# A change to a kernel

A Trainium2 kernel in Tile for eight cores. Each change is traced through the code before it is run; then its result is given, and at the end why.

## The inputs

From the reference program:

~~~python
D_MODEL = 1024
BATCH = 1
SEQ = 1024
DEPTH = 2
CHUNK = 64
Q_BLOCK = 128
HEAD_DIM = 64
ROPE_THETA = 10000.0
EPS = 1e-6
N_HEADS_TOTAL = D_MODEL // HEAD_DIM
SB_HEADS = N_HEADS_TOTAL // 4
SB_WIDTH = SB_HEADS * HEAD_DIM
SW_HEADS = N_HEADS_TOTAL // 2
SW_KV_HEADS = SW_HEADS // 4
SW_WINDOW = 128
SW_WINDOW_CHUNKS = SW_WINDOW // CHUNK
SW_WIDTH = SW_HEADS * HEAD_DIM
ML_HEADS = N_HEADS_TOTAL // 4
ML_NOPE = HEAD_DIM
ML_ROPE = HEAD_DIM // 2
ML_V = HEAD_DIM
ML_Q_RANK = D_MODEL // 4
ML_KV_RANK = D_MODEL // 8
ML_WIDTH = ML_HEADS * ML_V
MIX_WIDTH = SB_WIDTH + SW_WIDTH + ML_WIDTH
D_FF = 4 * D_MODEL
IN_SB = 3 * SB_WIDTH
IN_SW = SW_WIDTH + 2 * SW_KV_HEADS * HEAD_DIM
IN_ML = ML_Q_RANK + ML_KV_RANK + ML_ROPE
IN_WIDTH = IN_SB + IN_SW + IN_ML
kernel_name = "hybrid_stickbreak_swa_mla_block"
_drawn_inputs = setup_float32
def setup_float32(seed: int = 0) -> dict:
    key = jax.random.key(0)
    ks = jax.random.split(key, 16)
    def nrm(k, shape, scale):
        return jax.random.normal(k, shape, jnp.float32) * scale
    def gain(k, shape):
        return 1.0 + 0.02 * jax.random.normal(k, shape, jnp.float32)
    return {
        "x": nrm(ks[0], (BATCH, SEQ, D_MODEL), 1.0),
        "attn_norm": gain(ks[1], (DEPTH, D_MODEL)),
        "w_in": nrm(ks[2], (DEPTH, D_MODEL, IN_WIDTH), D_MODEL ** -0.5),
        "mla_q_norm": gain(ks[3], (DEPTH, ML_Q_RANK)),
        "mla_kv_norm": gain(ks[4], (DEPTH, ML_KV_RANK)),
        "w_mla_uq": nrm(ks[5], (DEPTH, ML_Q_RANK, ML_HEADS * (ML_NOPE + ML_ROPE)), ML_Q_RANK ** -0.5),
        "w_mla_ukv": nrm(ks[6], (DEPTH, ML_KV_RANK, ML_HEADS * (ML_NOPE + ML_V)), ML_KV_RANK ** -0.5),
        "sink_logits": nrm(ks[7], (DEPTH, SW_HEADS), 0.5),
        "group_norm": gain(ks[8], (DEPTH, MIX_WIDTH)),
        "w_out": nrm(ks[9], (DEPTH, MIX_WIDTH, D_MODEL), MIX_WIDTH ** -0.5),
        "mlp_norm": gain(ks[10], (DEPTH, D_MODEL)),
        "w_mlp_in": nrm(ks[11], (DEPTH, D_MODEL, D_FF), D_MODEL ** -0.5),
        "w_mlp_out": nrm(ks[12], (DEPTH, D_FF, D_MODEL), D_FF ** -0.5),
        "final_norm": gain(ks[13], (D_MODEL,)),
    }
def setup_float32(seed=0):
    import zlib
    import numpy as np
    out = dict(_drawn_inputs(seed))
    spreads = {}
    factors = {'mla_q_norm': 8.0,
     'mla_kv_norm': 4.655,
     'sink_logits': 8.0,
     'group_norm': 3.171,
     'mlp_norm': 3.036,
     'final_norm': 2.711}
    for name, (base, spread) in spreads.items():
        noise = np.random.default_rng([zlib.crc32(name.encode()), seed]).standard_normal(out[name].shape)
        drawn = base * np.exp(spread * noise) if base else spread * noise
        out[name] = __import__('jax').numpy.asarray(drawn.astype(out[name].dtype))
    for name, factor in factors.items():
        out[name] = (out[name] * factor).astype(out[name].dtype)
    return out
def setup_inputs():
    return {k: jnp.asarray(v).astype(jnp.bfloat16) for k, v in setup_float32(0).items()}
~~~

## The kernel

This version passes the check below. Parts that the changes do not touch are left out, as marked.

~~~python
import numpy as np
import ml_dtypes
import concourse.bass as bass
from concourse import mybir
BF = mybir.dt.bfloat16
F32 = mybir.dt.float32
HF = mybir.dt.float16
AF = mybir.ActivationFunctionType
OP = mybir.AluOpType
AX = mybir.AxisListType
EPS = 1e-6
ALL = ("core_a", "core_b", "hbm")
GROUPS = [list(range(8))]
NEG = -30000.0
L = 2
# ... lines 16 to 22 left out
def _const_tables():
# ... lines 24 to 27 left out
    ones = np.ones((128, 128))
# ... lines 29 to 40 left out
    common = np.concatenate([ident, negtri, negones, ones, ones / 128, ones / 256, ones / 512, ones / 1024, perm128, permml], axis=1)
    half = []
    for h in range(2):
# ... lines 44 to 47 left out
        kc = np.arange(256)[None, :] // 64
        lim = np.where(row < 64, h, 2 + h)
        ml = np.where(kc <= lim, 0.0, NEG)
        half.append(np.concatenate([sb, ml], axis=1))
    half = np.stack(half).reshape(256, 320)
# ... lines 53 to 60 left out
    cml = np.concatenate([np.ones((64, 1024)), c, c, np.zeros((32, 1024))])
    sml = np.concatenate([np.zeros((64, 1024)), s, s, np.zeros((32, 1024))])
    rope = np.stack([csw, ssw, cml, sml], axis=1)
    rope = rope.reshape(128, 4, 8, 128).transpose(2, 0, 1, 3).reshape(8 * 128, 512)
    return common, half, rope
def kernel(tc, ins, outs):
    nc = tc.nc
    bf = ml_dtypes.bfloat16
    common_np, half_np, rope_np = _const_tables()
# ... lines 70 to 76 stand in the diff
            tc.psum_pool(name="ps", bufs=1) as pp:
        def bank(b, shape=(128, 512), dt=F32, name="bank"):
            return pp.tile(list(shape), dt, tag=f"b{b}", name=name)
# ... lines 80 to 116 stand in the diff
            return i
        SY = mybir.DependencyInfo(mybir.DependencyClass.Sync, mybir.DependencyReason.DATA)
        def load(out, in_, src=None):
            d = nc.sync.dma_start(out=out, in_=in_)
            if src is not None:
                tc.add_manual_dep(d.ins, src.ins.name, SY, reason="prefetch order")
        def alloc_in():
            l = len(Wml)
            Wml.append(wp.tile([128, 8, 416], BF, tag="wml", name=f"wml{l}"))
            Wsb.append(wp.tile([128, 8, 768], BF, tag="wsb", name=f"wsb{l}"))
# ... lines 127 to 163 stand in the diff
        for k in range(8):
            T.transpose(xps[:, k, :], x_tok[:, 128 * k:128 * k + 128], identb[:])
        X = []
        for p, (c, n) in enumerate(PIECES):
            X.append(ap.tile([128, 8, n], F32, tag=f"x{p}", name=f"x{p}"))
            (V.tensor_copy if p % 2 == 0 else S.copy)(X[p][:], xps[:, :, c:c + n])
        gps = bank(0, (128, 64), F32, "gps")
# ... lines 171 to 186 stand in the diff
        def rsqrt_eps(out, ms):
            n = int(np.prod(out.shape[1:]))
            lg = tp.tile([128, 256], F32, tag="lg", name="lg")
            view = lg[:, 0:n]
            if len(out.shape) == 3:
                view = view.rearrange("p (a b) -> p a b", b=128)
            act_exp(view, ms, AF.Ln, bias=epst[:])
            act_exp(out, view, AF.Exp, scale=-0.5)
        def a2a(pairs, stream, pattern="R p S f -> S p R f", rep=None):
# ... lines 196 to 204 left out
        o1024b = cp.tile([128, 128], BF, name="o1024b")
        V.tensor_copy(o1024b[:], o1024)
        def scaled(src, col, n, name):
            t = tp2.tile([128, 8, n], F32, tag="xgn", name=name)
            V.tensor_tensor(t[:], src, gains[:, col:col + 8].unsqueeze(2).to_broadcast([128, 8, n]), OP.mult)
            return t
        def piece_rstd(x, p, n, b, name):
            sq = tp2.tile([128, 8, n], BF, tag="sqp", name="sqp_" + name)
            S.activation(sq[:], x[:], AF.Square)
            ps = bank(b, (128, 128), F32, "ms_" + name)
            for k in range(8):
                T.matmul(ps[:, 0:n], o1024, sq[:, k, :], start=(k == 0), stop=(k == 7))
            rs = tp2.tile([128, 2, n], F32, tag="rs", name="rs_" + name)
            act_exp(rs[:, 0, :], ps[:, 0:n], AF.Ln, bias=epst[:])
            act_exp(rs[:, 1, :], rs[:, 0, :], AF.Exp, scale=-0.5)
            return rs[:, 1, :]
        class Proj:
            def __init__(self, l):
                self.l = l
                self.h = []
                self.s_ml = ap.tile([96, 8, 128], HF, tag="s_ml", name="s_ml")
                self.s_mlq = ap.tile([96, 8, 64], HF, tag="s_mlq", name="s_mlq")
                self.s_vml = ap.tile([128, 8, 64], HF, tag="s_vml", name="s_vml")
                self.s_sb = ap.tile([64, 8, 192], HF, tag="s_sb", name="s_sb")
# ... lines 229 to 234 stand in the diff
                c, n = PIECES[ps[0]][0], sum(PIECES[p][1] for p in ps)
                hT = ap.tile([128, 8, n], HF, tag=f"hT{ps[0]}_{n}", name=f"hT{ps[0]}")
                self.h.append((c, n, hT))
                for p in ps:
                    pc, pn = PIECES[p]
# ... lines 240 to 250 stand in the diff
                for k in range(8):
                    T.matmul(self.lat[64:96, 3, c:c + n], Wml[l][:, k, 384:416], hT[:, k, :], start=(k == 0), stop=(k == 7))
# ... lines 253 to 271 stand in the diff
                S.activation(sql[:], lat[:, 0:3, :], AF.Square)
# ... lines 273 to 282 stand in the diff
                T.matmul(lms[:, 1, :], o128, sql[:, 2, :], start=True, stop=True)
                lr = tp.tile([128, 2, 128], F32, tag="lr", name="lr")
                rsqrt_eps(lr[:], lms[:])
                self.cT = cT = tp.tile([128, 3, 128], HF, tag="cT", name="cT")
                for m, gc, li in ((0, 48 + 2 * l, 0), (1, 49 + 2 * l, 0), (2, 52 + l, 1)):
                    V.scalar_tensor_tensor(cT[:, m, :], lat[:, m, :], gains[:, gc:gc + 1], lr[:, li, :], OP.mult, OP.mult)
            def send_sb(self):
                sbp, sbv = self.sbp, self.sbv
                sview = self.s_sb[:].rearrange("p (t q h) f -> p t q h f", t=2, q=2)
                for par in range(2):
                    r0 = 64 * par
                    S.copy(sview[:, :, par, :, 128:192], sbp[r0:r0 + 64, 0:2, :].rearrange("p t (h f) -> p t h f", h=2))
                    for hh in range(2):
                        V.tensor_copy(sview[:, :, par, hh, 0:128], sbp[r0:r0 + 64, 2:4, :])
                vv = self.s_vsb[:].rearrange("p (j h) f -> p j h f", h=2)
                for hh in range(2):
                    S.copy(vv[:, :, hh, :], sbv[:].rearrange("p (j f) -> p j f", f=64))
                r_sb = ap.tile([64, 8, 192], HF, tag="r_sb", name="r_sb")
                r_vsb = ap.tile([128, 8, 64], HF, tag="r_vsb", name="r_vsb")
                a2a([(r_sb[:], self.s_sb[:]), (r_vsb[:], self.s_vsb[:])], "sb")
                return r_sb, r_vsb
            def up(self):
                l, cT = self.l, self.cT
                qml = bank(3, (128, 4, 128), F32, "qml")
                for j in range(4):
                    for k in range(2):
                        T.matmul(qml[0:96, j, :], Wuq[l][:, k, 96 * j:96 * j + 96], cT[:, k, :], start=(k == 0), stop=(k == 1))
                kml = bank(4, (128, 4, 128), F32, "kml")
                for j in range(4):
                    T.matmul(kml[0:64, j, :], Wukv[l][:, 128 * j:128 * j + 64], cT[:, 2, :], start=True, stop=True)
                vml = bank(5, (128, 256), F32, "vml")
                T.matmul(vml[:].rearrange("p (j f) -> p j f", f=64), cT[:, 2, :], Wukv[l][:].rearrange("p (j f) -> p j f", f=128)[:, :, 64:128], start=True, stop=True)
                self.qml, self.kml, self.vml = qml, kml, vml
            def send_ml(self):
# ... lines 317 to 336 left out
                r_ml = ap.tile([96, 8, 128], HF, tag="r_ml", name="r_ml")
                r_mlq = ap.tile([96, 8, 64], HF, tag="r_mlq", name="r_mlq")
                r_vml = ap.tile([128, 8, 64], HF, tag="r_vml", name="r_vml")
                a2a([(r_ml[:], s_ml[:]), (r_mlq[:], s_mlq[:]), (r_vml[:], s_vml[:])], "ml")
                return r_ml, r_mlq, r_vml
            def send_sw(self):
                swq, swkv, s_sw, s_vsw = self.swq, self.swkv, self.s_sw, self.s_vsw
                wa = tp.tile([128, 5, 128], HF, tag="wa", name="wa")
                wb = tp.tile([128, 5, 128], HF, tag="wb", name="wb")
                for dst, ti in ((wa, 0), (wb, 1)):
                    V.tensor_tensor(dst[:, 0:4, :], swq[:], rope[:, ti:ti + 1, :].to_broadcast([128, 4, 128]), OP.mult)
                for dst, ti in ((wa, 0), (wb, 1)):
                    V.tensor_tensor(dst[:, 4, :], swkv[:, 0, :], rope[:, ti, :], OP.mult)
                wview = s_sw[:].rearrange("p (t q) f -> p t q f", q=2)
                for g in range(2):
                    S.copy(s_vsw[:, 4 * g:4 * g + 4, :], swkv[:, 1, 64 * g:64 * g + 64].unsqueeze(1).to_broadcast([128, 4, 64]))
                qrots = [bank(b, (128, 4, 128), F32, "qrot") for b in (7, 6)]
                krot = bank(0, (128, 2, 128), F32, "krot")
                for par in range(2):
# ... lines 356 to 358 left out
                    S.copy(wview[:, :, par, 0:128], qrots[par][0:64])
                for par in range(2):
                    c0 = 64 * par
                    T.matmul(krot[0:64, par, :], ident[:, c0:c0 + 64], wa[:, 4, :], start=True, stop=False)
                    T.matmul(krot[0:64, par, :], perm128[:, c0:c0 + 64], wb[:, 4, :], start=False, stop=True)
                for g in range(2):
                    V.tensor_copy(s_sw[:, 4 * g:4 * g + 4, 128:256], krot[0:64, g:g + 1, :].to_broadcast([64, 4, 128]))
                r_sw = ap.tile([64, 8, 256], HF, tag="r_sw", name="r_sw")
                r_vsw = ap.tile([128, 8, 64], HF, tag="r_vsw", name="r_vsw")
# ... lines 368 to 384 stand in the diff
            zv = [zb[b_][:, o_:o_ + 64 * (8 - kb)] for kb, (b_, o_) in enumerate(offs)]
            for kb in (1, 7, 2, 6, 3, 5, 4, 0):
                z = zv[kb]
                T.matmul(z.rearrange("p (r f) -> p r f", f=64), r_sb[:, kb, 0:128], r_sb[:, kb:8, 128:192], start=(kb < 5), stop=False, skip_group_check=True)
                T.matmul(z[:, 0:64], ident, sbmask, start=False, stop=True, skip_group_check=True)
            spw = ap.tile([128, 2, 8, 512], HF, tag="ys", name="spw")
            sp, wt = spw[:, 0], spw[:, 1]
            sps_i = []
            for kb in (7, 6, 5, 4, 3, 2, 1, 0):
                n = 64 * (8 - kb)
                sps_i.append(S.activation(sp[:, kb, 512 - n:512], zv[kb], AF.Softplus, scale=0.125))
            pre = S.preload_act_table_set("natural_log_exp_and_others")
            for i_ in sps_i:
# ... lines 398 to 406 stand in the diff
            G.tensor_copy(vwin[64:128, 1:8, :], r_vsw[64:128, 0:7, :])
            smx = [tp.tile([128, 4], F32, tag=f"smx{i}", name="smx") for i in range(2)]
            ssum = [tp.tile([128, 3, 4], F32, tag=f"ssum{i}", name="ssum") for i in range(2)]
            sub = [tp.tile([128, 4, 128], F32, tag=f"sub{i}", name="sub") for i in range(2)]
            pwn = [tp.tile([128, 4, 128], HF, tag=f"pwn{i}", name="pwn") for i in range(2)]
            ptw = [tp.tile([128, 4, 128], HF, tag=f"ptw{i}", name="ptw") for i in range(2)]
            o_sw = ap.tile([64, 8, 128], HF, tag="o_sw", name="o_sw")
            def sw_scores(i):
                swb = bank(6 + i, (128, 4, 128), F32, f"sw{i}")
                for r in range(4 * i, 4 * i + 4):
                    sc = swb[:, r % 4, :]
                    T.matmul(sc[64:128, :], r_sw[:, r, 64:128], r_sw[:, r, 128:256], start=True, stop=True, skip_group_check=True)
                    T.matmul(sc[0:64, 0:64], r_sw[:, r, 0:64], r_sw[:, r, 128:192], start=True, stop=True, skip_group_check=True)
                    if r > 0:
                        T.matmul(sc[0:64, 64:128], r_sw[:, r, 0:64], r_sw[:, r - 1, 192:256], start=True, stop=True, skip_group_check=True)
                    else:
                        V.memset(sc[0:64, 64:128], NEG)
                V.reduce_max(smx[i][:], swb[:], axis=AX.X)
                V.tensor_scalar(smx[i][:], smx[i][:], sink8[:, l:l + 1], None, OP.max)
                V.tensor_tensor(sub[i][:], swb[:], smx[i][:].unsqueeze(2).to_broadcast([128, 4, 128]), OP.subtract)
            def sw_exp(i):
                act_exp(sub[i][:], sub[i][:], AF.Exp, scale=0.125)
                act_exp(ssum[i][:, 1], smx[i][:], AF.Exp, bias=sinkb[:, l:l + 1], scale=-0.125)
                V.reduce_sum(ssum[i][:, 0], sub[i][:], axis=AX.X)
                V.tensor_tensor(ssum[i][:, 0], ssum[i][:, 0], ssum[i][:, 1], OP.add)
                V.reciprocal(ssum[i][:, 2], ssum[i][:, 0])
                V.tensor_tensor(pwn[i][:], sub[i][:], ssum[i][:, 2].unsqueeze(2).to_broadcast([128, 4, 128]), OP.mult)
            def sw_out(i):
                twb = bank(6 + i, (128, 4, 128), HF, "twb")
# ... lines 436 to 438 left out
                osw = bank(6 + i, (128, 4, 128), F32, f"osw{i}")
                for r in range(4 * i, 4 * i + 4):
                    oc = osw[0:64, r % 4, :]
                    T.matmul(oc[:, 64:128], r_vsw[:, r, :], ptw[i][:, r % 4, 64:128], start=True, stop=True, skip_group_check=True)
                    T.matmul(oc[:, 0:64], vwin[:, r, :], ptw[i][:, r % 4, 0:64], start=True, stop=True, skip_group_check=True)
                S.copy(o_sw[:, 4 * i:4 * i + 4, :], osw[0:64])
            pt = ap.tile([128, 8, 512], HF, tag="hm", name="pt")
            msc = 96.0 ** -0.5
            SBANK = ((5,), (3,), (2, 1), (0, 4))
            def ml_scores(i):
                ncol = 256 * (i + 1)
                halves = [(c, min(512, ncol - c)) for c in range(0, ncol, 512)]
                sbk = [bank(b, name=f"s{i}") for b in SBANK[i]]
                mx = tp2.tile([128, 4], F32, tag="mx", name="mx")
                for hi, (c, n) in enumerate(halves):
                    last = c + n == ncol
                    T.matmul(sbk[hi][:, 0:n].rearrange("p (b f) -> p b f", f=128), r_mlq[:, 2 * i:2 * i + 2, :].rearrange("p r f -> p (r f)"), r_ml[:, c // 128:(c + n) // 128, 0:128], start=True, stop=not last, skip_group_check=True)
                    if last:
                        T.matmul(sbk[hi][:, n - 256:n], ident, mlmask, start=False, stop=True, skip_group_check=True)
                    V.reduce_max(mx[:, hi:hi + 1], sbk[hi][:, 0:n], axis=AX.X)
                if len(halves) == 2:
                    V.tensor_tensor(mx[:, 0:1], mx[:, 0:1], mx[:, 1:2], OP.max)
                V.tensor_scalar(mx[:, 2:3], mx[:, 0:1], -msc, None, OP.mult)
                return ncol, halves, sbk, mx
            def ml_probs(i, st):
                ncol, halves, sbk, mx = st
# ... lines 465 to 471 stand in the diff
                V.tensor_scalar(pe[:, 0:ncol], pe[:, 0:ncol], sm[:, 2:3], None, OP.mult)
                tb = bank(SBANK[i][0], (128, 8, 128), HF, "tb")
                nb = ncol // 128
# ... lines 475 to 480 stand in the diff
                    nn = 64 * (8 - kk)
                    T.matmul(zv[kb][:, n - nn:n], negones, sp[:, kk, 512 - nn:512], start=False, stop=False, skip_group_check=True)
                T.matmul(zv[kb], negtri, sp[:, kb, 512 - n:512], start=False, stop=True, skip_group_check=True)
                return act_exp(wt[:, kb, 512 - n:512], zv[kb], AF.Exp, scale=0.125)
# ... lines 485 to 518 stand in the diff
            sw_out(0)
            osb = bank(4, name="osb")
            for kb in range(8):
# ... lines 522 to 528 stand in the diff
            st1 = ml_scores(1)
            st2 = ml_scores(2)
# ... lines 531 to 543 stand in the diff
                T.matmul(oml[0:64, c:512], r_vml[:, kb, :], pt[:, kb, c:512], start=(kb == 0), stop=(kb == 7), skip_group_check=True)
# ... lines 545 to 551 stand in the diff
            hxa = ap.tile([128, 4, 8, 8, 32], BF, tag="ys", name="hxa")
# ... lines 553 to 567 stand in the diff
            def mlp_norm():
                sq = tp.tile([128, 8, 128], BF, tag="sq", name="sq_mlp")
                for p, (c, n) in enumerate(PIECES):
                    S.activation(sq[:, :, c:c + n], x1[p][:], AF.Square)
                ms2 = bank(5, (128, 128), F32, "ms2")
                for k in range(8):
                    T.matmul(ms2[:], o1024, sq[:, k, :], start=(k == 0), stop=(k == 7))
                lg2 = tp.tile([128, 256], F32, tag="lg", name="lg2")
                act_exp(lg2[:, 0:128], ms2[:], AF.Ln, bias=epst[:])
                act_exp(r2[:], lg2[:, 0:128], AF.Exp, scale=-1.0)
            def mlp_in(p):
                c, n = PIECES[p]
                nt = 8 * n
                hm = ap.tile([128, 4, nt], BF, tag=f"hm{p % 2}", name="hm")
                for m in range(4):
                    hp = bank(m % 2, name="hp")
                    for k in range(8):
# ... lines 585 to 591 stand in the diff
                nt = 8 * n
                ys = ysa[:, p % 2]
                yr = yra[:, p]
                for m2 in range(4):
                    yp = bank(2 + m2 % 2, name="yp")
                    for mm in range(2):
                        m = 2 * m2 + mm
                        for k in range(4):
                            T.matmul(yp[:, mm * nt:mm * nt + nt], W2[l][:, k, 128 * m:128 * m + 128], hm[:, k, :], start=(k == 0), stop=(k == 3))
                    dst = ys[:, :, 2 * m2:2 * m2 + 2, :].rearrange("p r m f -> p m r f")
                    src = yp[:, 0:2 * nt].rearrange("p (m r f) -> p m r f", m=2, f=n)
                    if m2 % 2:
                        V.tensor_copy(dst, src)
                    else:
                        S.copy(dst, src)
                a2a([(yr, ys.rearrange("p r m f -> p r (m f)"))], f"rs{p}")
            def reduce_piece(p):
                c, n = PIECES[p]
                red = bank(4, name="red")
                for r in range(8):
                    T.matmul(red[:, 0:8 * n], identb[:], yra[:, p, r, :], start=(r == 0), stop=(r == 7))
                dl = tp2.tile([128, 8, n], F32, tag="pe", name="dl")
                V.tensor_tensor(dl[:], red[:, 0:8 * n].rearrange("p (m f) -> p m f", f=n), r2[:, c:c + n].unsqueeze(1).to_broadcast([128, 8, n]), OP.mult)
                X[p] = ap.tile([128, 8, n], F32, tag=f"x{p}", name=f"x{p}")
                return V.tensor_tensor(X[p][:], dl[:], x1[p][:], OP.add)
            if l + 1 == L:
                oall = wp.tile([128, 8, 1024], BF, tag="wo", name="oall")
            def final_piece(p):
                c, n = PIECES[p]
                xs = scaled(X[p][:], 56, n, "xf")
                r = piece_rstd(X[p], p, n, 5, "fin")
                oT = ap.tile([128, 8, n], BF, tag=f"oT{p % 2}", name="oT")
                V.tensor_tensor(oT[:], xs[:], r.unsqueeze(1).to_broadcast([128, 8, n]), OP.mult)
                ops = bank(6 + p % 2, (128, 8, 128), BF, "ops")
                for k in range(8):
                    T.transpose(ops[0:n, k, :], oT[:, k, :], identb[:])
                ofin = ap.tile([128, 1024], BF, tag=f"ofin{p % 2}", name="ofin")
                S.copy(ofin[c:c + n, 0:512], ops[0:n, 0:4].rearrange("p k f -> p (k f)"))
                V.tensor_copy(ofin[c:c + n, 512:1024], ops[0:n, 4:8].rearrange("p k f -> p (k f)"))
                a2a([(oall[c:c + n], ofin[c:c + n, :])], f"ag{p}", rep="R p f -> S p R f")
                nc.sync.dma_start(out=outs[0][0].rearrange("(r p) d -> p r d", p=128)[c:c + n], in_=oall[c:c + n])
            last = l + 1 == L
            hm = mlp_in(0)
            mlp_out(0, hm)
            mlp_norm()
            hm = mlp_in(1)
            mlp_out(1, hm)
            hm = mlp_in(2)
# ... lines 640 to 663 stand in the diff
~~~

## The check

Each version is built for the chip and then run in the instruction-level simulator with its race detector on. The run must end, and the outputs must be finite and agree with the reference within bounds. A version can fail by a data race, a semaphore race, a deadlock, NaN or inf, wrong values, a read of memory that it has not written, or a refusal by the build. The simulator fills memory that was never written with NaN and refuses most reads of bytes that still belong to an earlier tile. Tile gives a tile its slot at its first write; tiles of one tag take their slots in the order in which the code first writes them, while other ready work may be reordered; a deadlock over slots is found when the kernel is built.

## Change 1, to the kernel above

~~~diff
--- before.py
+++ after.py
@@ -70,7 +70,6 @@
     common_d = nc.inline_tensor(common_np.astype(np.float16), name="k_common")
     half_d = nc.inline_tensor(half_np.astype(np.float16), name="k_half")
     rope_d = nc.inline_tensor(rope_np.astype(np.float32), name="k_rope")
-    pid = nc.sync.partition_id()
     V, S, T, G = nc.vector, nc.scalar, nc.tensor, nc.gpsimd
     with tc.sbuf_pool(name="const", bufs=1) as cp, tc.sbuf_pool(name="wts", bufs=1) as wp, \
             tc.sbuf_pool(name="act", bufs=1) as ap, tc.sbuf_pool(name="tmp", bufs=1) as tp, tc.sbuf_pool(name="tmp2", bufs=2) as tp2, \
@@ -80,37 +79,36 @@
         x_tok = ap.tile([128, 1024], BF, name="x_tok")
         nc.sync.dma_start(out=x_tok[:], in_=ins["x"][0])
         common = cp.tile([128, 10, 128], HF, name="common")
-        nc.scalar.dma_start(out=common[:], in_=common_d[:, :].rearrange("p (a b) -> p a b", b=128))
+        nc.sync.dma_start(out=common[:], in_=common_d[:, :].rearrange("p (a b) -> p a b", b=128))
         ident = common[:, 0, :]
         negtri, negones = common[:, 1, :], common[:, 2, :]
         ones, o128, o256, o512, o1024 = (common[:, j, :] for j in range(3, 8))
         perm128, permml = common[:, 8, :], common[:, 9, :]
+        exp_set = [S.preload_act_table_set("natural_log_exp_and_others")]
         identb = cp.tile([128, 128], BF, name="identb")
         nc.vector.tensor_copy(identb[:], ident)
         gst = cp.tile([64, 128], BF, name="gst")
         nc.vector.memset(gst[:], 0.0)
-        for l in range(L):
-            nc.scalar.dma_start(out=gst[8 * l:8 * l + 8, :], in_=ins["attn_norm"][l].rearrange("(k p) -> k p", p=128))
-            nc.scalar.dma_start(out=gst[16 + 8 * l:24 + 8 * l, :], in_=ins["mlp_norm"][l].rearrange("(k p) -> k p", p=128))
-            nc.scalar.dma_start(out=gst[32 + 8 * l:40 + 8 * l, :], in_=ins["group_norm"][l].rearrange("(k p) -> k p", p=128))
-            nc.scalar.dma_start(out=gst[48 + 2 * l:50 + 2 * l, :], in_=ins["mla_q_norm"][l].rearrange("(k p) -> k p", p=128))
-            nc.scalar.dma_start(out=gst[52 + l:53 + l, :], in_=ins["mla_kv_norm"][l].rearrange("(k p) -> k p", p=128))
-        nc.scalar.dma_start(out=gst[56:64, :], in_=ins["final_norm"].rearrange("(k p) -> k p", p=128))
+        sink1 = cp.tile([1, 2], BF, name="sink1")
+        with tc.issue_after(exp_set[0].ins):
+            for r0, nm, pat in ((0, "attn_norm", "l (k p) -> (l k) p"), (48, "mla_q_norm", "l (k p) -> (l k) p"), (52, "mla_kv_norm", "l (k p) -> (l k) p"),
+                                (16, "mlp_norm", "l (k p) -> (l k) p"), (32, "group_norm", "l (k p) -> (l k) p"), (56, "final_norm", "(k p) -> k p")):
+                src = ins[nm].rearrange(pat, p=128)
+                nc.scalar.dma_start(out=gst[r0:r0 + src.shape[0], :], in_=src)
+            nc.scalar.dma_start(out=sink1[:], in_=ins["sink_logits"].rearrange("l o -> o l"))
         epst = cp.tile([128, 1], F32, name="epst")
         nc.vector.memset(epst[:], EPS)
-        sink1 = cp.tile([1, 2], BF, name="sink1")
-        nc.scalar.dma_start(out=sink1[:], in_=ins["sink_logits"].rearrange("l o -> o l"))
         half = cp.tile([128, 320], HF, name="half")
         rope = cp.tile([128, 4, 128], F32, name="rope")
+        pid = nc.gpsimd.partition_id()
         hsel = pid % 2
-        nc.sync.dma_start(out=half[:], in_=half_d[bass.ds(hsel * 128, 128), :])
-        nc.sync.dma_start(out=rope[:], in_=rope_d[bass.ds(pid * 128, 128), :].rearrange("p (a b) -> p a b", b=128))
+        nc.gpsimd.dma_start(out=rope[:], in_=rope_d[bass.ds(pid * 128, 128), :].rearrange("p (a b) -> p a b", b=128))
+        nc.gpsimd.dma_start(out=half[:], in_=half_d[bass.ds(hsel * 128, 128), :])
         sbmask, mlmask = half[:, 0:64], half[:, 64:320]
         Wml, Wsb, Wsw, Wuq, Wukv, Wo, W1, W2 = [], [], [], [], [], [], [], []
         NS = mybir.DependencyInfo(mybir.DependencyClass.NoSync, mybir.DependencyReason.DATA)
         def after(a, b):
             tc.add_manual_dep(a.ins, b.ins.name, NS, reason="order")
-        exp_set = [S.preload_act_table_set("natural_log_exp_and_others")]
         def act_exp(*a, **k):
             i = S.activation(*a, **k)
             after(i, exp_set[0])
@@ -127,37 +125,37 @@
             Wsw.append(wp.tile([128, 8, 768], BF, tag="wsw", name=f"wsw{l}"))
             Wuq.append(wp.tile([128, 2, 384], BF, tag="wuq", name=f"wuq{l}"))
             Wukv.append(wp.tile([128, 512], BF, tag="wukv", name=f"wukv{l}"))
-        def load_in_ml(l, src=None):
+        def chunks_in(l):
             wv = ins["w_in"][l].rearrange("(k p) n -> p k n", p=128)
+            out = []
             for k0 in (0, 4):
-                load(Wml[l][:, k0:k0 + 4, :], wv[:, k0:k0 + 4, 1536:1952], src)
-            load(Wuq[l][:], ins["w_mla_uq"][l].rearrange("(k p) n -> p k n", p=128), src)
-            load(Wukv[l][:], ins["w_mla_ukv"][l], src)
-        def load_in_s(l, which, src=None):
-            wv = ins["w_in"][l].rearrange("(k p) n -> p k n", p=128)
-            t, lo = ((Wsb[l], 0), (Wsw[l], 768))[which]
-            for k0 in (0, 4):
-                load(t[:, k0:k0 + 4, :], wv[:, k0:k0 + 4, lo:lo + 768], src)
-        def load_out(l, src=None):
+                out.append([(Wml[l][:, k0:k0 + 4, :], wv[:, k0:k0 + 4, 1536:1952])])
+            out.append([(Wuq[l][:], ins["w_mla_uq"][l].rearrange("(k p) n -> p k n", p=128)), (Wukv[l][:], ins["w_mla_ukv"][l])])
+            for t, lo in ((Wsb[l], 0), (Wsw[l], 768)):
+                for k0 in (0, 4):
+                    out.append([(t[:, k0:k0 + 4, :], wv[:, k0:k0 + 4, lo:lo + 768])])
+            return out
+        def chunks_out(l):
             Wo.append(wp.tile([128, 8, 1024], BF, tag="wo", name=f"wo{l}"))
-            wv = ins["w_out"][l].rearrange("(k p) n -> p k n", p=128)
-            for k0 in range(0, 8, 2):
-                load(Wo[l][:, k0:k0 + 2, :], wv[:, k0:k0 + 2, :], src)
-        def load_mlp(l, src=None):
             W1.append(wp.tile([128, 8, 512], BF, tag="w1", name=f"w1{l}"))
             W2.append(wp.tile([128, 4, 1024], BF, tag="w2", name=f"w2{l}"))
-            wv = ins["w_mlp_in"][l].rearrange("(k p) n -> p k n", p=128)
-            for k0 in range(0, 8, 4):
-                load(W1[l][:, k0:k0 + 4, :], wv[:, k0:k0 + 4, :], src)
-            wv = ins["w_mlp_out"][l].rearrange("(k p) n -> p k n", p=128)
-            for k0 in range(0, 4, 2):
-                load(W2[l][:, k0:k0 + 2, :], wv[:, k0:k0 + 2, :], src)
+            out = []
+            for t, nm, kc, ks in ((Wo, "w_out", 8, 2), (W1, "w_mlp_in", 8, 4), (W2, "w_mlp_out", 4, 2)):
+                wv = ins[nm][l].rearrange("(k p) n -> p k n", p=128)
+                for k0 in range(0, kc, ks):
+                    out.append([(t[l][:, k0:k0 + ks, :], wv[:, k0:k0 + ks, :])])
+            return out
+        pending = []
+        def feed(src=None):
+            if pending:
+                for o, i in pending.pop(0):
+                    load(o, i, src)
         alloc_in()
-        load_in_ml(0)
-        load_in_s(0, 0)
-        load_in_s(0, 1)
-        load_out(0)
-        load_mlp(0)
+        pending.extend(chunks_in(0))
+        order = [0, 1, 3, 4, 2, 5, 6]
+        pending[:] = [pending[i] for i in order]
+        while pending:
+            feed()
         PIECES = [(0, 32), (32, 32), (64, 32), (96, 32)]
         NP = len(PIECES)
         xps = bank(2, (128, 8, 128), BF, "xps")
@@ -171,16 +169,17 @@
         T.matmul(gps[:], gst[:], ident[0:64, 0:64], start=True, stop=True)
         gains = cp.tile([128, 64], F32, name="gains")
         V.tensor_copy(gains[:], gps[:])
-        sps = bank(1, (128, 2), F32, "sps")
-        T.matmul(sps[:], ones[0:1, :], sink1[:], start=True, stop=True)
+        gO = cp.tile([64, L, 16], F32, name="gO")
+        for q in range(2):
+            V.tensor_copy(gO[:].rearrange("p l (k q) -> p q (l k)", q=2)[:, q], gains[64 * q:64 * q + 64, 32:48])
         sinkb = cp.tile([128, 2], F32, name="sinkb")
-        V.tensor_copy(sinkb[:], sps[:])
         sink8 = cp.tile([128, 2], F32, name="sink8")
-        V.tensor_scalar(sink8[:], sps[:], 8.0, None, OP.mult)
+        def load_sinks():
+            sps = bank(5, (128, 2), F32, "sps")
+            T.matmul(sps[:], ones[0:1, :], sink1[:], start=True, stop=True)
+            V.tensor_copy(sinkb[:], sps[:])
+            V.tensor_scalar(sink8[:], sps[:], 8.0, None, OP.mult)
         pin = tc.keep_in_program_order
-        def fold_out(l):
-            for k in range(8):
-                pin(V.tensor_scalar(Wo[l][:, k, :], Wo[l][:, k, :], gains[:, 32 + 8 * l + k:33 + 8 * l + k], None, OP.mult))
         def fold_w1(l):
             for k in range(8):
                 pin(V.tensor_scalar(W1[l][:, k, :], W1[l][:, k, :], gains[:, 16 + 8 * l + k:17 + 8 * l + k], None, OP.mult))
@@ -229,6 +228,7 @@
                 self.s_vsb = ap.tile([128, 8, 64], HF, tag="s_vsb", name="s_vsb")
                 self.s_sw = ap.tile([64, 8, 256], HF, tag="s_sw", name="s_sw")
                 self.s_vsw = ap.tile([128, 8, 64], HF, tag="s_vsw", name="s_vsw")
+                self.swq = self.sbv = None
                 self.lat = bank(6, (128, 4, 128), F32, "lat")
                 self.sbp = bank(7, (128, 4, 128), F32, "sbp")
             def norm(self, ps):
@@ -240,11 +240,9 @@
                     xs = scaled(X[p][:], 8 * self.l, pn, "xs")
                     r = piece_rstd(X[p], p, pn, 5, "attn")
                     V.tensor_tensor(hT[:, :, pc - c:pc - c + pn], xs[:], r.unsqueeze(1).to_broadcast([128, 8, pn]), OP.mult)
-            def qk(self):
+            def qk(self, i=-1):
                 l = self.l
-                c, n, hT = self.h[-1]
-                if len(self.h) == 1:
-                    self.swq = None
+                c, n, hT = self.h[i]
                 for m in range(3):
                     for k in range(8):
                         T.matmul(self.lat[:, m, c:c + n], Wml[l][:, k, 128 * m:128 * m + 128], hT[:, k, :], start=(k == 0), stop=(k == 7))
@@ -253,19 +251,26 @@
                 for m in range(4):
                     for k in range(8):
                         T.matmul(self.sbp[:, m, c:c + n], Wsb[l][:, k, 128 * m:128 * m + 128], hT[:, k, :], start=(k == 0), stop=(k == 7))
-            def qk_sw(self):
+            def sv(self, i=-1):
+                l = self.l
+                if self.sbv is None:
+                    self.sbv = bank(2, (128, 256), F32, "sbv")
+                c, n, hT = self.h[i]
+                for k in range(8):
+                    T.matmul(self.sbv[c:c + n, :], hT[:, k, :], Wsb[l][:, k, 512:768], start=(k == 0), stop=(k == 7))
+            def sw(self, i=-1):
                 l = self.l
                 if self.swq is None:
                     self.swq = bank(0, (128, 4, 128), F32, "swq")
                     self.swkv = bank(1, (128, 2, 128), F32, "swkv")
-                for c, n, hT in self.h:
-                    for m in range(4):
-                        for k in range(8):
-                            T.matmul(self.swq[:, m, c:c + n], Wsw[l][:, k, 128 * m:128 * m + 128], hT[:, k, :], start=(k == 0), stop=(k == 7))
+                c, n, hT = self.h[i]
+                for m in range(4):
                     for k in range(8):
-                        T.matmul(self.swkv[:, 0, c:c + n], Wsw[l][:, k, 512:640], hT[:, k, :], start=(k == 0), stop=(k == 7))
-                    for k in range(8):
-                        T.matmul(self.swkv[c:c + n, 1, :], hT[:, k, :], Wsw[l][:, k, 640:768], start=(k == 0), stop=(k == 7))
+                        T.matmul(self.swq[:, m, c:c + n], Wsw[l][:, k, 128 * m:128 * m + 128], hT[:, k, :], start=(k == 0), stop=(k == 7))
+                for k in range(8):
+                    T.matmul(self.swkv[:, 0, c:c + n], Wsw[l][:, k, 512:640], hT[:, k, :], start=(k == 0), stop=(k == 7))
+                for k in range(8):
+                    T.matmul(self.swkv[c:c + n, 1, :], hT[:, k, :], Wsw[l][:, k, 640:768], start=(k == 0), stop=(k == 7))
             def latents(self):
                 l, lat = self.l, self.lat
                 sql = tp.tile([128, 3, 128], BF, tag="sql", name="sql")
@@ -273,10 +278,6 @@
                 self.kra = kra = tp.tile([96, 2, 128], HF, tag="kra", name="kra")
                 V.tensor_tensor(kra[64:96, 0, :], lat[64:96, 3, :], rope[64:96, 2, :], OP.mult)
                 V.tensor_tensor(kra[64:96, 1, :], lat[64:96, 3, :], rope[64:96, 3, :], OP.mult)
-                self.sbv = bank(2, (128, 256), F32, "sbv")
-                for c, n, hT in self.h:
-                    for k in range(8):
-                        T.matmul(self.sbv[c:c + n, :], hT[:, k, :], Wsb[l][:, k, 512:768], start=(k == 0), stop=(k == 7))
                 lms = bank(5, (128, 2, 128), F32, "lms")
                 T.matmul(lms[:, 0, :], o256, sql[:, 0, :], start=True, stop=False)
                 T.matmul(lms[:, 0, :], o256, sql[:, 1, :], start=False, stop=True)
@@ -368,17 +369,28 @@
                 a2a([(r_sw[:], s_sw[:]), (r_vsw[:], s_vsw[:])], "sw")
                 return r_sw, r_vsw
         pr = Proj(0)
-        pr.norm(range(NP))
-        pr.qk()
+        for ps in ((0, 1), (2, 3)):
+            pr.norm(ps)
+            pr.qk()
         for l in range(L):
-            pr.latents()
-            r_sb, r_vsb = pr.send_sb()
-            pr.qk_sw()
+            if l == 0:
+                pr.sv(0)
+                pr.sv(1)
+                pr.latents()
+                r_sb, r_vsb = pr.send_sb()
+                pr.sw(0)
+                pr.sw(1)
+            else:
+                pr.sv()
+                pr.latents()
+                r_sb, r_vsb = pr.send_sb()
+                pr.sw()
             pr.up()
+            if l == 0:
+                load_sinks()
             r_sw, r_vsw = pr.send_sw()
             r_ml, r_mlq, r_vml = pr.send_ml()
-            if l + 1 < L:
-                alloc_in()
+            pending.extend(chunks_out(l))
             rO = ap.tile([64, 16, 128], HF, tag="rO", name="rO")
             offs = [(0, 0), (1, 0), (2, 0), (3, 0), (4, 0), (3, 320), (2, 384), (1, 448)]
             zb = [bank(i, name=f"z{i}") for i in range(5)]
@@ -398,9 +410,8 @@
                 after(i_, exp_set[0])
                 after(pre, i_)
             exp_set[0] = pre
-            if l + 1 < L:
-                load_in_ml(l + 1, sps_i[3])
-                load_in_s(l + 1, 0, sps_i[3])
+            for i_ in (0, 3, 5, 7):
+                feed(sps_i[i_])
             vwin = tp.tile([128, 8, 64], HF, tag="vwin", name="vwin")
             G.memset(vwin[64:128, 0, :], 0.0)
             G.tensor_copy(vwin[0:64, :, :], r_vsw[0:64, :, :])
@@ -465,7 +476,7 @@
                 pe = tp2.tile([128, 1024], HF, tag="pe", name="pe")
                 sm = tp2.tile([128, 4], F32, tag="sm", name="sm")
                 for hi, (c, n) in enumerate(halves):
-                    act_exp(pe[:, c:c + n], sbk[hi][:, 0:n], AF.Exp, bias=mx[:, 2:3], scale=msc, accum_out=sm[:, hi:hi + 1])
+                    e = act_exp(pe[:, c:c + n], sbk[hi][:, 0:n], AF.Exp, bias=mx[:, 2:3], scale=msc, accum_out=sm[:, hi:hi + 1])
                 if len(halves) == 2:
                     V.tensor_tensor(sm[:, 0:1], sm[:, 0:1], sm[:, 1:2], OP.add)
                 V.reciprocal(sm[:, 2:3], sm[:, 0:1])
@@ -475,6 +486,7 @@
                 for kb in range(nb):
                     T.transpose(tb[:, kb, :], pe[:, 128 * kb:128 * kb + 128], ident)
                 V.tensor_copy(pt[:, 0:nb, 128 * i:128 * i + 128], tb[:, 0:nb, :])
+                return e
             def sb_weights(kb):
                 n = 64 * (8 - kb)
                 for kk in range(7, kb, -1):
@@ -485,34 +497,38 @@
             sqo = ap.tile([64, 16, 128], BF, tag="s_sw", name="sqo")
             rg = tp.tile([128, 3, 128], HF, tag="rg", name="rg")
             oN = ap.tile([128, 8, 128], HF, tag="oN", name="oN")
+            rOg = ap.tile([64, 16, 128], HF, tag="rOg", name="rOg")
             wps = []
             def group_out(g):
                 a, b, mat = ((0, 4, o256), (4, 12, o512), (12, 16, o256))[g]
                 gms = bank(5, (128, 128), F32, "gms")
+                G.tensor_tensor(rOg[:, a:b, :], rO[:, a:b, :], gO[:, l, a:b].unsqueeze(2).to_broadcast([64, b - a, 128]), OP.mult)
                 mid = (a + b) // 2
                 S.activation(sqo[:, a:mid, :], rO[:, a:mid, :], AF.Square)
                 V.tensor_tensor(sqo[:, mid:b, :], rO[:, mid:b, :], rO[:, mid:b, :], OP.mult)
                 for j in range(a, b):
                     T.matmul(gms[:], mat[0:64, :], sqo[:, j, :], start=(j == a), stop=(j == b - 1))
                 rsqrt_eps(rg[:, g, :], gms[:])
-                src = rO[:, a:b, :].rearrange("p (k q) f -> p k q f", q=2)
+                src = rOg[:, a:b, :].rearrange("p (k q) f -> p k q f", q=2)
                 nk = (b - a) // 2
                 for par in range(2):
                     V.tensor_tensor(oN[64 * par:64 * par + 64, a // 2:b // 2, :], src[:, :, par, :], rg[0:64, g:g + 1, :].to_broadcast([64, nk, 128]), OP.mult)
                 if not wps:
-                    wps.extend(bank(6 + i, (128, 4, 128), F32, f"wps{i}") for i in range(2))
-                for t0, t1 in (((0, 128),) if g < 2 else ((0, 32), (32, 64), (64, 128))):
+                    wps.extend(bank(6 + i, (128, 8, 64), F32, f"wps{i}") for i in range(2))
+                for h in range(2):
                     for m in range(8):
                         for k in range(a // 2, b // 2):
-                            T.matmul(wps[m // 4][:, m % 4, t0:t1], Wo[l][:, k, 128 * m:128 * m + 128], oN[:, k, t0:t1], start=(k == 0 and m % 4 == 0), stop=(k == 7), skip_group_check=True)
+                            T.matmul(wps[h][:, m, :], Wo[l][:, k, 128 * m:128 * m + 128], oN[:, k, 64 * h:64 * h + 64], start=(k == 0 and m == 0), stop=(k == 7), skip_group_check=True)
             sw_scores(0)
             sw_scores(1)
             st0 = ml_scores(0)
             for kb in (7, 6, 5, 4):
-                sb_weights(kb)
+                e = sb_weights(kb)
+            feed(e)
             sw_exp(0)
             for kb in (3, 2):
-                sb_weights(kb)
+                e = sb_weights(kb)
+            feed(e)
             sw_exp(1)
             for kb in (1, 0):
                 sb_weights(kb)
@@ -522,7 +538,7 @@
                 n = 64 * (8 - kb)
                 T.matmul(osb[0:64, 512 - n:512], r_vsb[:, kb, :], wt[:, kb, 512 - n:512], start=(kb == 0), stop=(kb == 7), skip_group_check=True)
             o_sb = ap.tile([64, 8, 64], HF, tag="o_sb", name="o_sb")
-            osb_i = S.copy(o_sb[:], osb[0:64, :].rearrange("p (r f) -> p r f", f=64))
+            S.copy(o_sb[:], osb[0:64, :].rearrange("p (r f) -> p r f", f=64))
             a2a([(rO[:, 0:4, :].rearrange("p j (h f) -> p (j h) f", h=2), o_sb[:])], "osb")
             sw_out(1)
             a2a([(rO[:, 4:12, :], o_sw[:])], "osw")
@@ -531,13 +547,10 @@
             ml_probs(0, st0)
             ml_probs(1, st1)
             st3 = ml_scores(3)
-            ml_probs(2, st2)
-            if l + 1 < L:
-                load_in_s(l + 1, 1, osb_i)
-            if l == 0:
-                fold_out(0)
+            feed(ml_probs(2, st2))
+            feed(ml_probs(3, st3))
             group_out(0)
-            ml_probs(3, st3)
+            group_out(1)
             oml = bank(1, name="oml")
             for kb in range(8):
                 c = 128 * (kb // 2)
@@ -545,7 +558,6 @@
             o_ml = ap.tile([64, 8, 64], HF, tag="o_ml", name="o_ml")
             S.copy(o_ml[:], oml[0:64, :].rearrange("p (r f) -> p r f", f=64))
             a2a([(rO[:, 12:16, :].rearrange("p j (h f) -> p (j h) f", h=2), o_ml[:])], "oml")
-            group_out(1)
             fold_w1(l)
             group_out(2)
             x1, hx, xg = [], [], []
@@ -553,15 +565,14 @@
             for p, (c, n) in enumerate(PIECES):
                 xg.append(ap.tile([128, 8, n], BF, tag=f"xg{p}", name=f"xg{p}"))
                 hx.append(hxa[:, p])
-                for i in range(2):
-                    V.tensor_tensor(xg[p][:, 4 * i:4 * i + 4, :], wps[i][:, :, c:c + n], X[p][:, 4 * i:4 * i + 4, :], OP.add)
+                V.tensor_tensor(xg[p][:], wps[p // 2][:, :, c % 64:c % 64 + n], X[p][:], OP.add)
                 a2a([(hx[p], xg[p][:])], f"ag{p}", rep="R p k f -> S p R k f")
             for p, (c, n) in enumerate(PIECES):
                 x1.append(ap.tile([128, 8, n], F32, tag=f"x1{p}", name=f"x1{p}"))
-                for i in range(2):
-                    x1_i = V.tensor_tensor(x1[p][:, 4 * i:4 * i + 4, :], wps[i][:, :, c:c + n], X[p][:, 4 * i:4 * i + 4, :], OP.add)
+                V.tensor_tensor(x1[p][:], wps[p // 2][:, :, c % 64:c % 64 + n], X[p][:], OP.add)
             if l + 1 < L:
-                load_out(l + 1, x1_i)
+                alloc_in()
+                pending.extend(chunks_in(l + 1))
             yra = ap.tile([128, 4, 8, 256], BF, tag="yra", name="yra")
             ysa = ap.tile([128, 2, 8, 8, 32], BF, tag="hm", name="ysa")
             r2 = ap.tile([128, 128], F32, tag="r2", name="r2")
@@ -585,7 +596,9 @@
                         T.matmul(hp[:, 0:nt].rearrange("p (r f) -> p r f", f=n), W1[l][:, k, 128 * m:128 * m + 128], hx[p][:, :, k, :], start=(k == 0), stop=(k == 7))
                     rl = tp2.tile([128, 512], BF, tag="rl", name="rl")
                     S.activation(rl[:, 0:nt], hp[:, 0:nt], AF.Relu)
-                    V.tensor_tensor(hm[:, m, :], rl[:, 0:nt], rl[:, 0:nt], OP.mult)
+                    h_i = V.tensor_tensor(hm[:, m, :], rl[:, 0:nt], rl[:, 0:nt], OP.mult)
+                    if m % 2 == 0:
+                        feed(h_i)
                 return hm
             def mlp_out(p, hm):
                 c, n = PIECES[p]
@@ -640,24 +653,28 @@
             reduce_piece(0)
             if last:
                 final_piece(0)
-            else:
-                fold_out(l + 1)
             mlp_out(2, hm)
             hm = mlp_in(3)
             reduce_piece(1)
             if last:
                 final_piece(1)
-            mlp_out(3, hm)
-            reduce_piece(2)
-            if last:
+                mlp_out(3, hm)
+                reduce_piece(2)
                 final_piece(2)
                 reduce_piece(3)
                 final_piece(3)
             else:
                 pr = Proj(l + 1)
-                pr.norm((0, 1, 2))
+                pr.norm((0, 1))
+                mlp_out(3, hm)
                 pr.qk()
-                x2_i = reduce_piece(3)
+                reduce_piece(2)
+                pr.norm((2,))
+                pr.sv()
+                pr.sw()
+                reduce_piece(3)
+                pr.qk()
                 pr.norm((3,))
+                pr.sv(1)
+                pr.sw(1)
                 pr.qk()
-                load_mlp(l + 1, x2_i)
~~~

### Trace

1. The diff, in order.
 - Setup: `pid` moves to gpsimd. The `common` load goes to the sync queue, the `gst`/`sink1` loads sit under `issue_after`, and `rope`/`half` load on gpsimd.
 - Weights: the loaders become chunk lists with `pending`/`feed`.
 - Gains: new `gO` [64,2,16]; `load_sinks` uses bank 5; `fold_out` is removed.
 - `Proj`: `qk(i)`, `sv(i)` (bank 2) and `sw(i)` (banks 0, 1) handle one entry of `self.h`. `sbv` leaves `latents`.
 - Layer head: split `norm`/`qk`, then `sv`/`sw` calls that differ by layer.
 - Attention: eight feeds, and `ml_probs` returns `e`.
 - `group_out`: `rOg`, with `wps` as [128,8,64] in banks 6 and 7. The order becomes `ml_probs(3)`, `group_out(0)`, `group_out(1)`, then `oml`.
 - Tail: `xg`/`x1` take one op per piece; `alloc_in` and `chunks_in(l + 1)` come after `x1`; `mlp_in` feeds on even m; the next layer's `norm`/`qk`/`sv`/`sw` are interleaved with the reductions.

2. Gain rows. `"l (k p) -> (l k) p"` gives 16 rows at 0, 16 and 32, 4 rows at 48 and 2 at 52, and `"(k p) -> k p"` gives 8 at 56. The old code put layer l of `mla_q_norm` at 48+2l and of `mla_kv_norm` at 52+l, so the rows match. `gst` is zeroed before the loads, and its remaining rows 54 and 55 stay zero. `sink1` is created before its DMA.

3. Feed counts. `chunks_in` has 2+1+4 = 7 entries. `order` names 0 to 6 once each, and the `while` drains them all. `chunks_out` has 4+2+2 = 8. Its feeds are 4 in the `sps_i` loop, 2 after `sb_weights`, and 2 on `ml_probs(2)` and `ml_probs(3)`, which makes 8. All of `Wo[l]` is therefore issued before `group_out(0)`. The 7 chunks for the next layer meet 4 pieces x 2 feeds = 8, so the list is empty after `mlp_in(3)` at m=0. Every layer-1 input weight is written before `pr.qk()`.

4. Does `load_sinks` deadlock on bank 5? `up` writes `vml = bank(5, ...)`, and `sps` in the same tag is written next in code, while `self.vml` is still to be read in `send_ml`. The `sps` write must wait for that release. The printed part of `send_ml` takes nothing from `sinkb` or `sink8`; their first readers are `sw_scores` and `sw_exp`, which come later. Other ready work may pass the waiting matmul, so the printed lines form no cycle. Lines 317 to 336 are left out and nothing is assumed of them.

5. Group gain. For q=1, k=3, l=1, the write puts `gains[64+p, 32+11]` into `gO[p,1,7]`. Column 43 is 32+8l+k, and head 7 maps to k=3, par=1 in `oN`, so the old fold on `Wo` is reproduced on the activation. `sqo` still squares the unscaled `rO`, as required. The gpsimd multiply has only SBUF operands, which respects the rule that GpSimd has no PSUM access.

6. `wps` accumulation. Each bank holds 8x64 fp32 = 2048 bytes. The start is true only at k=0, m=0, which happens in `group_out(0)` alone. The Trainium skill's PSUM page states that one start clears the bits of the bank across the written quadrants and that later matmuls overwrite clear columns, then add. Columns m=1..7 thus begin fresh and groups 1 and 2 add. The readers use `wps[p // 2][:, :, c % 64:c % 64 + n]`: p=3 has c=96, so bank 7, columns 32 to 63, which is right.

7. Layer 0 head. `norm((0, 1))` appends (0,64) and `qk()` takes it; `norm((2, 3))` appends (64,64) and `qk()` takes it. Then `sv(0)`, `sv(1)`, `sw(0)` and `sw(1)` cover tokens 0 to 127. Nothing is missing.

8. Layer 1 head, run by hand. In the `else` branch, `Proj(1)` starts with `self.h = []` and `self.swq = self.sbv = None`.
 - `pr.norm((0, 1))`: h[0] = (0, 64). `pr.qk()` with i=-1 fills `lat`/`sbp` columns 0 to 63.
 - `reduce_piece(2)`, `pr.norm((2,))`: `self.h.append((c, n, hT))` makes h[1] = (64, 32).
 - `pr.sv()`, `pr.sw()`: i=-1 is now h[1], so they write tokens 64 to 95.
 - `pr.qk()`: h[1], columns 64 to 95.
 - `pr.norm((3,))`: h[2] = (96, 32).
 - `pr.sv(1)`, `pr.sw(1)`: h[1] a second time, tokens 64 to 95.
 - `pr.qk()`: h[2], columns 96 to 127.
 - At l=1, the `else` of the loop runs `pr.sv()` and later `pr.sw()`: h[2], tokens 96 to 127.

 `qk` covers all three entries, so `latents` finds a complete `lat`.

9. Who writes `sbv[0:64]` in layer 1? The only writer is `T.matmul(self.sbv[c:c + n, :], ...)`, with c in {64, 64, 96}. A partition offset of 64 or 96 reaches no lower partition, and `sv` is never called with 0 or before the second `norm`. Partitions 0 to 63 of that tile are never written. The quadrant-wide bit setting noted for PSUM touches bits only and stays in quadrants 2 and 3, so it supplies no data.

10. Who reads them? `send_sb` has `S.copy(vv[:, :, hh, :], sbv[:].rearrange("p (j f) -> p j f", f=64))` over all 128 partitions, right after `latents`. Bank 2 last held `yp = bank(2 + m2 % 2, name="yp")` from `mlp_out(3, hm)`, so those bytes still belong to an earlier tile. No semaphore or schedule alters this. `swq[:, m, 0:64]`, `swkv[:, 0, 0:64]` and `swkv[0:64, 1, :]` have the same hole, and `send_sw` reads them whole.

11. Remaining places. `hT` tags are hT0_64, hT2_64, hT2_32 and hT3_32, with no clash. `alloc_in` at the new spot follows the last layer-0 reads of those weights. `oall` in tag `wo` is first written after `Wo[1]` was last used.

12. Weighing. Layer 0 traces clean, and the slot wait in step 4 closes on the printed lines. The missing tokens 0 to 63 of `sbv` in layer 1 are certain on every schedule and are met at `send_sb`, before any wrong number could reach an output. The forecast is a refused read of PSUM that this tile never wrote.

Verdict before the run: it reads memory that it has not written, or goes out of bounds (chance of passing: 3 in 100).

### Result

The version read memory that it had not written, or went out of bounds.

~~~text
concourse.bass_interp.WorkerFailure: Worker process crashed during simulation: 2 (exit code 1), 3 (exit code 1), 5 (exit code 1), 6 (exit code 1), 7 (exit code 1)
Worker 2 raised RuntimeError: Attempt to read data for psum tensor sbv_1706 (id: 91) accessed memory that's potentially conflicting with
- yp_1586 (line 78, id: 87)
(The other workers' errors are in this exception's `raised`, and on stderr.)
~~~

## Trying a fix

Steps 8 to 10 found it: worker 2's `sbv_1706` (id 91) is layer 1's `sbv`, and `yp_1586` (id 87, made at line 78 in `bank`) is the earlier bank 2 tile. The `pr.sv()` and `pr.sw()` before `reduce_piece(3)` must take entry 0.

~~~diff
--- before.py
+++ after.py
@@ -671,6 +671,6 @@
                 reduce_piece(2)
                 pr.norm((2,))
-                pr.sv()
-                pr.sw()
+                pr.sv(0)
+                pr.sw(0)
                 reduce_piece(3)
                 pr.qk()
~~~

Entries 0, 1 and 2 now write tokens 0 to 63, 64 to 95 and 96 to 127 once each, so `sbv`, `swq` and `swkv` are complete before `send_sb` and `send_sw`. No tile is added, and `hT0` is ready since `norm((0, 1))`. The run stopped at layer 1's head, so a later race or wrong value could still be hidden, above all in the left-out lines. The printed lines show none, so a pass is likely. Chance of passing: 90 in 100.

The patched version passed the check.

The run confirms that the build and the simulated run of all eight cores end with outputs within bounds; the patched version was not run on a chip. The patch cures the fault: tokens 0 to 63 now get their `sv` and `sw` products in layer 1. It gives up no part of the change and no overlap, and the printed code shows no other place to mend. The two calls were not tested apart.

## Why change 1 failed

The check's own rule decides: the simulator refuses most reads of bytes that still belong to an earlier tile, this `S.copy` among them. Before the change, `latents` and `qk_sw` looped with `for c, n, hT in self.h:`, so every entry was covered.

A chip would be harmed too. By the code, those tokens' values and sliding-window projections are never computed, and the Trainium skill's PSUM page says that unwritten bytes keep their old data. That is not run.

The trace in hindsight. The forecast was right, and by the real cause. Steps 8 to 10 decided it, and they hold. The recounts hold too: 7 and 8 chunks, 2048 bytes per `wps` bank, column 43 and head 7 in step 5.

Step 4 leans on left-out lines of `send_ml`, both for the reader of `self.vml` and for what else is there; the patched version, which keeps `load_sinks` on bank 5, settles that doubt. The hole in `swq` and `swkv` named in step 10 is the same missing entry; no run shows its read, and the patched version closes it with `pr.sw(0)`.

To carry over. Where a change splits a loop over a growing list into calls with a default index of -1, list which entry each call takes, and check that together they cover every entry before a whole-tile read.
